# A change to a kernel

A Trainium2 kernel in raw Bass. Each change is traced through the code before it is run; then its result is given, and at the end why.

## The inputs

From the reference program:

~~~python
D_MODEL = 1024
BATCH = 1
SEQ = 512
DEPTH = 2
DEC_BATCH = 8
DEC_SEQ = 16
PAST_LEN = 512
CHUNK = 64
Q_BLOCK = 128
MIX_DIM = D_MODEL
D_FF = 2816
FFN_RES = 0.5
EPS = 1e-6
MLA_HEADS = 8
MLA_NOPE = 64
MLA_ROPE = 32
MLA_V = 64
MLA_Q_LORA = 256
MLA_KV_LORA = 128
ROPE_THETA = 10000.0
MLA_SCALE = (MLA_NOPE + MLA_ROPE) ** -0.5
ML_HEADS = 4
ML_DK = 64
ML_DV = 64
ML_CONV = 4
HG_HEADS = 4
HG_DK = 64
HG_DV = 64
SPLIT_SIZES = (MLA_Q_LORA, MLA_KV_LORA, MLA_ROPE,
               2 * ML_HEADS * ML_DK, ML_HEADS * ML_DV, ML_HEADS * ML_DV, ML_HEADS, ML_HEADS,
               HG_HEADS * HG_DK, HG_HEADS * HG_DK, HG_HEADS * HG_DV, HG_HEADS * HG_DV)
IN_DIM = sum(SPLIT_SIZES)
kernel_name = 'hybrid_stream_mla_mlstm_hgrn2_step'
~~~

The reference program's inputs, by name, type and shape:

~~~text
x_prompt: float32 [1, 512, 1024]
x_sample: float32 [8, 16, 1024]
cache_ckv: float32 [2, 8, 512, 128]
cache_kpe: float32 [2, 8, 512, 32]
state_mlstm_c: float32 [2, 8, 4, 64, 64]
state_mlstm_n: float32 [2, 8, 4, 64]
state_mlstm_m: float32 [2, 8, 4]
state_mlstm_conv: float32 [2, 8, 3, 512]
state_hgrn: float32 [2, 8, 4, 64, 64]
ln_gains: float32 [2, 6, 1024]
w_ffn_in: float32 [2, 2, 1024, 5632]
w_ffn_out: float32 [2, 2, 2816, 1024]
w_in: float32 [2, 1024, 2472]
w_out: float32 [2, 1024, 1024]
mla_q_norm: float32 [2, 256]
mla_kv_norm: float32 [2, 128]
mla_w_uq: float32 [2, 256, 768]
mla_w_uk: float32 [2, 128, 8, 64]
mla_w_uv: float32 [2, 128, 8, 64]
ml_conv_w: float32 [2, 4, 512]
ml_conv_b: float32 [2, 512]
ml_gate_bias: float32 [2, 2, 4]
hg_lb_raw: float32 [2, 256]
hg_norm: float32 [2, 64]
~~~

## The kernel

This version passes the check below. Parts that the changes do not touch are left out, as marked.

~~~python
from contextlib import ExitStack
import numpy as np
import concourse.bass as bass
from concourse import mybir
F32 = mybir.dt.float32
F32R = mybir.dt.float32r
U8 = mybir.dt.uint8
ACT = mybir.ActivationFunctionType
ALU = mybir.AluOpType
AX_X = mybir.AxisListType.X
P = 128
LAYERS, D, DFF = 2, 1024, 2816
TP, NSEQ, TS = 512, 8, 16
T = TP + NSEQ * TS
HALF = T // 2
KD = D // P
TILES = T // P
PT_ = TP // P
# ... lines 19 to 21 left out
H, NOPE, ROPE, QL, KVL = 8, 64, 32, 256, 128
QK = NOPE + ROPE
MLA_SCALE = float(QK) ** -0.5
MH, DK = 4, 64
# ... lines 26 to 33 left out
PROJ = FFN_UNITS
# ... lines 35 to 48 left out
NPC = len(PIECES)
READ = KD - 2
SPLIT_PRE = {0: 0, 1: NPC, 2: 2 * NPC + KD}
SPLIT_MIX = 2 * NPC
G_LN, G_Q, G_KV, G_CW, G_CB, G_END = 0, 48, 50, 51, 67, 71
# ... lines 54 to 91 left out
    def __init__(self, sem, per_layer, credit=0):
        self.sem, self.per_layer, self.credit = sem, per_layer, credit
    def nth(self, l, k):
        return self.sem, l * self.per_layer + (k + 1 + self.credit)
class Chain:
    def __init__(self, eng, sem):
        self.eng, self.sem, self.n = eng, sem, 0
    def link(self, ins):
        self.n += 1
        ins.then_inc(self.sem, 1)
        self.eng.wait_ge(self.sem, self.n)
def encoder(nc, A, O):
# ... lines 104 to 109 left out
    def event(name, per_layer, credit=0):
        return Event(sem(name), per_layer, credit)
    X = tile(ctx, "x", [P, KD, T])
    Y = tile(ctx, "y", [P, KD, T])
# ... lines 114 to 122 left out
    CNT = tile(ctx, "cnt", [P, 4, NSEQ * 3])
# ... lines 124 to 141 left out
    AT = tile(ctx, "at", [P, TILES, 2, 2, P])
    QK1 = tile(ctx, "qk1", [P, 2, T])
    SELG = tile(ctx, "selg", [P, 2, P])
    GB = tile(ctx, "gb", [P, 2, T])
    UB = tile(ctx, "ub", [P, 2, T])
    R = tile(ctx, "r", [P, T])
    IDENT = tile(ctx, "ident", [P, P])
    ONES = tile(ctx, "ones", [P, P])
    PAR = tile(ctx, "par", [P, LAYERS * G_END + 2 * LAYERS])
    GBIAS = tile(ctx, "gbias", [36, LAYERS])
    HGN = tile(ctx, "hgn", [P, LAYERS, DK])
    HB = tile(ctx, "hb", [P, LAYERS, 6])
    COLS = tile(ctx, "cols", [P, TILES + 1])
    RT, EPSC = COLS[:, 0:TILES], COLS[:, TILES:TILES + 1]
    SPIN = tile(ctx, "spin", [P, 1], F32R)
    PS = ctx.enter_context(nc.psum_tensor("ps", [P, 8, 512], F32))
    SY, SX = UB[:, 0, :], UB[:, 1, :]
    END_X, END_Y = (0, 6, 0, 6, 0), (4, 6, 0, 4, 6)
    psf = PS[:, :, :].rearrange("p b n -> p (b n)")
# ... lines 161 to 181 left out
    HGG = tile(s_hg, "hgg", [P, TILES, MH, DK])
# ... lines 183 to 190 left out
    EXTP = tile(s_ml, "extp", [P, 4, TP + 3])
    EXTS = tile(s_ml, "exts", [P, 4, NSEQ, TS + 3])
    MISC = tile(s_ml, "misc", [P, T])
    CQ = tile(s_mla, "cq", [P, 2, T])
    CKVT = tile(s_mla, "ckvt", [P, T])
    KPER = tile(s_mla, "kper", [P, T])
    WUQ = tile(s_mla, "wuq", [P, 2, H, P])
    WUK = tile(s_mla, "wuk", [P, H, NOPE])
    WUV = tile(s_mla, "wuv", [P, H * 64])
# ... lines 200 to 222 left out
    QPE = tile(s_w, "qpe", [P, NSEQ, H, TS])
    CTOK = tile(s_w, "ctok", [P, TILES, KVL])
    s_p = ExitStack()
    WUKT = tile(s_p, "wukt", [NOPE, H, P])
    QT = tile(s_p, "qt", [P, 2, T])
    KT = tile(s_p, "kt", [P, 2, TP])
    VM = tile(s_p, "vm", [P, PT_, H * 64])
    PB = tile(s_p, "pb", [P, 2, TP])
# ... lines 231 to 241 left out
    MX = tile(s_w, "mx", [P, 4, 4])
    s_w.close()
    ROPET, SWAP, PAIR, KPT = UB[NOPE:P, 0, :], UB[0:QK, 1, 0:P], UB[NOPE:P, 1, P:P + ROPE], GB
    SC, DROP = PB[0:NSEQ * 3, 0, :], KPER[0:MH, :]
# ... lines 246 to 272 left out
    drained = sem("drained")
# ... lines 274 to 283 left out
    xl_ready = event("xl_ready", 3 * NPC + KD)
# ... lines 285 to 290 left out
    hl_ready = event("hl_ready", n_h, 2)
    mla_in = sem("mla_in")
# ... lines 293 to 299 stand in the diff
    v_ps, v_sb = event("v_ps", PT_), event("v_sb", PT_)
    qk_ps, qk_sb, q_ready = event("qk_ps", 2 * H), event("qk_sb", 2 * H), event("q_ready", 2 * H)
# ... lines 302 to 304 left out
    s_ps, nm_sb, exp_sb = event("s_ps", NT), event("nm_sb", NT), event("exp_sb", NT)
    t_ps, pt_sb = event("t_ps", NT), event("pt_sb", NT)
    pv_ps, on_sb = event("pv_ps", NT), event("on_sb", NT)
    ot_ps, o_sb = event("ot_ps", H // 2), event("o_sb", H // 2)
    cache_in = [sem(f"cache_in{c}") for c in range(CBUF)]
    pn_zero, kn_sb = event("pn_zero", 1), event("kn_sb", 1)
    ct_ps, ct_sb = event("ct_ps", NSEQ), event("ct_sb", NSEQ)
    ss_ps, snm_sb, sexp_sb = event("ss_ps", NSEQ), event("snm_sb", NSEQ), event("sexp_sb", NSEQ)
    sp_sb, spt_ps, spt_sb = event("sp_sb", NSEQ), event("spt_ps", NSEQ), event("spt_sb", NSEQ)
    spv_ps, ol_sb = event("spv_ps", NSEQ), event("ol_sb", NSEQ)
    uo_ps, mla_done = event("uo_ps", 1), event("mla_done", 1)
# ... lines 316 to 318 left out
    cnt_sb = event("cnt_sb", 1)
    cs_ps, cn_ps, cn_sb = event("cs_ps", 1), event("cn_ps", 1), event("cn_sb", 1)
    ext_sb, conv_sb, csilu_sb = event("ext_sb", 1), event("conv_sb", 2), event("csilu_sb", 2)
# ... lines 322 to 327 left out
        event(n, TILES) for n in ("nb_ps", "mk_ps", "wexp_sb", "wt_sb", "kw_sb"))
# ... lines 329 to 334 left out
        event(n, 1) for n in ("za_sb", "zl_sb", "zs_sb", "zk_sb", "zd_sb", "ze_sb", "bc_sb"))
    kk_sb, hd_sb, he_sb, hq_sb = event("kk_sb", 1), event("hd_sb", 7), event("he_sb", 7), event("hq_sb", 7)
# ... lines 337 to 340 left out
        event(n, TILES) for n in ("kdt_sb", "ho_ps", "hsq_sb", "hrs_sb", "hr_sb", "oo_sb"))
# ... lines 342 to 352 left out
    def unit(l, base, i, j):
        return l * UNITS + (base + j) + 2 * i
    def turn(l, base, i, j):
        return (l * (UNITS // 2) + (base // 2 + 1) + i) * LOAD_INC
    def gain(l, g):
        at = l * G_Q + g if g < G_Q else LAYERS * G_Q + l * NB_COLS + g - G_Q
        return PAR[:, at:at + 1]
    def held(eng):
        eng.sem_inc(passed, 1)
# ... lines 362 to 498 left out
    def _(pe):
# ... lines 500 to 588 left out
        def spin(out, n):
            for _ in range(n):
                pe.matmul(out, SPIN[:, 0:1].broadcast_to([P, P]), SPIN[:, 0:1].broadcast_to([P, 512]),
                          start=True, stop=True)
# ... lines 593 to 653 left out
        def proj(l):
# ... lines 655 to 659 left out
            for i in range(2):
                for j in range(2):
                    begin(unit(l, PROJ + 6, i, j))
                    if i == 0 and j == 0:
                        for t in range(TILES):
# ... lines 665 to 733 stand in the diff
                if n < NLEV - 1:
                    pe.wait_ge(*hq_sb.nth(l, n))
# ... lines 736 to 749 left out
        def head_queries(l, h, half):
            if h:
                pe.wait_ge(*q_ready.nth(l, 2 * (h - 1) + half))
                pe.wait_ge(*qk_sb.nth(l, 2 * (h - 1) + half))
            for c in range(2):
                mm = pe.matmul(PS[:, half, 0:HALF], WUQ[:, c, h, :], CQ[:, c, half * HALF:(half + 1) * HALF],
                               start=c == 0, stop=c == 1)
            mm.then_inc(qk_ps.sem, 1)
        def pair_keys(l, pair):
            if pair:
                pe.wait_ge(*ql_sb.nth(l, 2 * pair - 1))
            pe.matmul(PS[:, 2, :], WUK[:, 2 * pair:2 * pair + 2, :].rearrange("p h d -> p (h d)"), CKVT[:, 0:TP],
                      start=True, stop=True).then_inc(keys_ps.sem, 1)
# ... lines 763 to 843 left out
        def stream_transpose(l, b):
# ... lines 845 to 853 left out
            pe.transpose(PS[:, 3, 0:P], PNEW[:, b, :], IDENT[:, :]).then_inc(spt_ps.sem, 1)
        def stream_values(l, b):
            pe.wait_ge(*spt_sb.nth(l, min(b + 1, NSEQ - 1)))
            for k in range(5):
                keys = CC[b % CBUF][:, k, :] if k < 4 else CTOK[:, PT_, :]
                mm = pe.matmul(latent_out(), keys, SPT[:, b % 2, k * P:(k + 1) * P],
                               start=k == 0, stop=k == 4)
# ... lines 861 to 871 stand in the diff
            for n in range(NT):
                h, i = divmod(n, PT_)
                if i == 1 and h + 1 < H:
                    head_queries(l, h + 1, 1)
# ... lines 876 to 894 left out
            pe.wait_ge(*exp_sb.nth(l, NT - 1))
            held(pe)
            spin(PS[:, 4, :], 3)
            pair_output(l, H // 2 - 1)
            pe.wait_ge(*kn_sb.nth(l, 0))
            stream_scores(l, 0)
            level_step(l, 0)
            stream_keys(l, 1)
            stream_rope_keys(l, 1)
            level_step(l, 1)
# ... lines 905 to 1114 left out
    def over(ap, n):
        return ap.unsqueeze(1).broadcast_to([ap.shape[0], n, ap.shape[1]])
    def two(ap):
        if len(ap.shape) == 3:
            return ap.rearrange("p a (h t) -> p (a h) t", h=2)
        return ap.rearrange("p (h t) -> p h t", h=2)
# ... lines 1121 to 1129 left out
    def _(act):
        chain = Chain(act, act_chain)
        def run(out, in_, func, **kw):
            return nc.scalar.activation(out, in_, func, **kw)
        def logarithms():
            nc.scalar.preload_act_table_set("natural_log_exp_and_others")
# ... lines 1136 to 1247 left out
        def square_x(l, c, pre):
            if c >= 3:
                act.wait_ge(*pre_added.nth(l, ADD * pre + c - 3))
            run(GB[:, c % 2, :] if c else SX, X[:, c, :], ACT.Square).then_inc(sq_ready.sem, 1)
        def high_of_x(l, pre, residual, n):
            c, cut = PIECES[n]
            if residual is not None:
                act.wait_ge(*x_ready.nth(residual[0], NPC * residual[1] + n))
            run(XH[:, c, cut], X[:, c, cut], ACT.Copy, scale=gain(l, 16 * pre + c)).then_inc(xh_ready.sem, 1)
            if cut.stop == T:
                square_x(l, c, pre)
        def proj(l):
            for n in range(PROJ_UNITS):
# ... lines 1261 to 1280 stand in the diff
                if n == 4:
                    act.wait_ge(*zd_sb.nth(l, 0))
# ... lines 1283 to 1313 stand in the diff
                    act.wait_ge(*s_ps.nth(l, PT_ * (h - 1) - 1))
                    act.wait_ge(*ql_ps.nth(l, h - 2))
                run(QT[0:NOPE, h % 2, half * HALF:(half + 1) * HALF], PS[0:NOPE, half, 0:HALF], ACT.Copy,
                    scale=MLA_SCALE).then_inc(qk_sb.sem, 1)
            def head_keys(h):
# ... lines 1319 to 1321 left out
                run(KT[0:NOPE, h % 2, :], PS[64 * (h % 2):64 * (h % 2) + 64, 2, :], ACT.Copy).then_inc(kt_sb.sem, 1)
# ... lines 1323 to 1327 left out
            def probabilities(n):
# ... lines 1329 to 1332 left out
                run(PB[:, n % 2, 0:(i + 1) * P], PS[:, 3 + n % 2, 0:(i + 1) * P], ACT.Exp,
                    bias=MX[:, n % 4, 1:2], accum_out=MX[:, n % 4, 2:3]).then_inc(exp_sb.sem, 1)
# ... lines 1335 to 1343 left out
            def gates_in():
                act.wait_ge(stored, l * (16 * LAYER_STORES) + 16 * 4)
                run(R[0:MH, :], MISC[32:32 + MH, :], ACT.Identity, bias=GBIAS[32:36, l:l + 1])
                run(GB[0:MH, 0, :], MISC[0:MH, :], ACT.Identity, bias=GBIAS[0:4, l:l + 1]).then_inc(ga_sb.sem, 1)
            def gates_log():
                act.wait_ge(*gab_sb.nth(l, 0))
                chain.link(run(GB[0:MH, 1, :], GB[0:MH, 1, :], ACT.Exp, scale=-1.0))
                run(GB[0:MH, 1, :], GB[0:MH, 1, :], ACT.Ln, bias=ONES[0:MH, 0:1]).then_inc(gl_sb.sem, 1)
            def first_tap(c):
                if c == 0:
                    act.wait_ge(*ext_sb.nth(l, 0))
                w, b = gain(l, G_CW + c), gain(l, G_CB + c)
                run(QKC[:, c, 0:TP], EXTP[:, c, 0:TP], ACT.Identity, scale=w, bias=b)
                run(QKC[:, c, TP:T].rearrange("p (b t) -> p b t", t=TS), EXTS[:, c, :, 0:TS], ACT.Identity,
                    scale=w, bias=b).then_inc(tap_sb.sem, 1)
            def gates_exp():
# ... lines 1360 to 1365 left out
                run(UB[0:MH, 0, :], UB[0:MH, 0, :], ACT.Exp).then_inc(ge_sb.sem, 1)
            def gate_columns():
                act.wait_ge(*gt_ps.nth(l, 0))
                run(GT[:, :, :].rearrange("p t g -> p (t g)"), psf[:, 0:T], ACT.Copy)
                run(DGB[:, :, :].rearrange("p h n -> p (h n)"), PS[:, 1, 256:280], ACT.Copy).then_inc(gt_sb.sem, 1)
            for half in range(2):
# ... lines 1372 to 1377 stand in the diff
            latent_queries(0)
            transposed(0)
            for n in range(NT):
# ... lines 1381 to 1393 left out
                if i == 2:
                    if h + 2 < H:
# ... lines 1396 to 1403 stand in the diff
                    gates_log()
                if n in (2, 5, 6, 8):
                    first_tap((2, 5, 6, 8).index(n))
# ... lines 1407 to 1410 left out
            def stream_keys(b):
# ... lines 1412 to 1415 left out
                run(KPT[0:ROPE, b % 2, 0:PAST], PS[0:ROPE, 1, :], ACT.Copy).then_inc(ct_sb.sem, 1)
            def stream_exp(b):
# ... lines 1418 to 1420 left out
                run(SP[:, b % 2, :], psf[:, 4 * 512:4 * 512 + PAST + TS], ACT.Exp,
                    bias=MX[:, b % 2, 1:2], accum_out=MX[:, b % 2, 2:3]).then_inc(sexp_sb.sem, 1)
            def stream_transposed(b):
# ... lines 1424 to 1426 left out
                run(SPT[:, b % 2, :], psf[:, 1024:1024 + T], ACT.Copy).then_inc(spt_sb.sem, 1)
            act.wait_ge(stored, l * (16 * LAYER_STORES) + 16 * 6)
            stream_keys(0)
            run(KN[:, :], KPER[NOPE:QK, TP:T], ACT.Copy).then_inc(kn_sb.sem, 1)
# ... lines 1431 to 1435 left out
            for b in range(NSEQ):
# ... lines 1437 to 1444 left out
                if b == 0:
                    act.wait_ge(ml_in, (l + 1) * 64)
                    run(MASKR[:, :, :], MASK[:, :, :], ACT.Copy)
                    run(IDR[:, :], IDENT[:, :], ACT.Copy).then_inc(mr_sb.sem, 1)
                if b == 4:
                    act.wait_ge(*conv_sb.nth(l, 1))
                    run(QE[:, :, :], BC[:, :, :], ACT.Exp)
                if b == 5:
                    act.wait_ge(*kd_sb.nth(l, 0))
# ... lines 1454 to 1459 stand in the diff
            act.wait_ge(*uo_ps.nth(l, 0))
            run(Y[:, 0:4, TP:T], PS[:, 3, :].rearrange("p (c t) -> p c t", t=P), ACT.Copy).then_inc(mla_done.sem, 1)
        def decays(l, n):
            act.wait_ge(*hd_sb.nth(l, n))
            w = TP if n < 3 else T
            run(DD[n % 2][:, :, 0:w], DD[n % 2][:, :, 0:w], ACT.Exp).then_inc(he_sb.sem, 1)
        def recurrent(l):
# ... lines 1467 to 1473 left out
            def keys(t):
# ... lines 1475 to 1477 left out
                run(KDT[:, t % 2, :], PS[:, 3, 0:256], ACT.Copy).then_inc(kdt_sb.sem, 1)
            def inverse_rms(t):
                act.wait_ge(*ho_ps.nth(l, t))
                run(OSQ[:, :, :].rearrange("p h v -> p (h v)"), HOUT, ACT.Square).then_inc(hsq_sb.sem, 1)
# ... lines 1482 to 1565 left out
    def _(dve):
        chain = Chain(dve, dve_chain)
        V = nc.vector
# ... lines 1569 to 1600 left out
        def down(l, base, add):
            def step(i, j):
# ... lines 1603 to 1605 left out
                ins = V.tensor_tensor(y, ps, y, ALU.add) if add else V.tensor_copy(y, ps)
# ... lines 1607 to 1614 left out
        def last_half(l, stage, h):
# ... lines 1616 to 1621 left out
            else:
                y = Y[:, KD - 1, h * HALF:(h + 1) * HALF]
                ins = V.tensor_tensor(y, PS[:, 4 + h, 0:HALF], y, ALU.add)
# ... lines 1625 to 1702 left out
        def hgrn_sums(l):
            dve.wait_ge(*ze_sb.nth(l, 0))
            chain.link(V.tensor_tensor(ZA, ZL, ZE, ALU.add))
            for g in range(2):
                for at in (*range(0, TP, P), *range(TP, T, TS)):
                    w = P if at < TP else TS
                    ins = V.tensor_tensor_scan(HF[:, g, at:at + w], ONES[:, 0:w], ZA[:, g, at:at + w], 0.0,
                                               ALU.mult, ALU.add)
            ins.then_inc(bc_sb.sem, 1)
        def output_gate(l):
# ... lines 1713 to 1718 stand in the diff
                j = n % 2
                b = 4 * j
                if 2 <= n < PROJ_UNITS - 1:
                    split_lo(l, PROJ + n - j, 0, j + 1)
# ... lines 1723 to 1728 stand in the diff
                    chain.link(V.tensor_copy(RT[:, :], PS[:, 3, 0:TILES]))
                four = PS[:, b:b + 4, 0:HALF].rearrange("p (c h) t -> p c h t", h=2)
                tokens = psf[:, b * 512:b * 512 + 1280].rearrange("p (t n) -> p t n", n=256)
                r_both = two(R[:, :]).unsqueeze(1).broadcast_to([P, 2, 2, HALF])
                r_token = RT[:, :].unsqueeze(2).broadcast_to([P, TILES, 256])
                if n < 3:
                    out = (HQ, HF, CQ)[n][:, :, :].rearrange("p c (h t) -> p c h t", h=2)
                    ins = V.tensor_tensor(out, four, r_both, ALU.mult)
                elif n == 3:
                    V.tensor_tensor(two(CKVT[:, :]), PS[:, b:b + 2, 0:HALF], two(R[:, :]), ALU.mult)
                    ins = V.tensor_tensor(two(MISC[:, :]), PS[:, b + 2:b + 4, 0:HALF], two(R[:, :]), ALU.mult)
                elif n in (4, 5):
                    for part in range(2):
# ... lines 1742 to 1744 left out
                        ins = V.tensor_tensor(EXTS[:, c, :, 3:3 + TS],
                                              PS[:, q + 1, TP - HALF:HALF].rearrange("p (b t) -> p b t", t=TS),
                                              R[:, TP:T].rearrange("p (b t) -> p b t", t=TS), ALU.mult)
                elif n == 6:
                    ins = V.tensor_tensor(VA[:, :, :, 0:DK],
                                          tokens.rearrange("p t (h v) -> p t h v", v=DK),
                                          RT[:, :].unsqueeze(2).unsqueeze(3).broadcast_to([P, TILES, MH, DK]), ALU.mult)
                elif n == 7:
                    ins = V.tensor_tensor(OG[:, :, :], tokens, r_token, ALU.mult)
                else:
                    out = (HI, HGG)[n - 8][:, :, :, :].rearrange("p t h v -> p t (h v)")
                    ins = V.tensor_tensor(out, tokens, r_token, ALU.mult)
                ins.then_inc(drained, 1)
# ... lines 1758 to 1789 stand in the diff
                    dve.wait_ge(*s_ps.nth(l, PT_ * (h - 1) - 1))
                    dve.wait_ge(*ql_ps.nth(l, h - 2))
                V.scalar_tensor_tensor(out=QT[NOPE:P, h % 2, half * HALF:(half + 1) * HALF],
                                       in0=PS[NOPE:P, half, 0:HALF], scalar=MLA_SCALE,
                                       in1=ROPET[:, half * HALF:(half + 1) * HALF],
                                       op0=ALU.mult, op1=ALU.mult).then_inc(q_ready.sem, 1)
# ... lines 1796 to 1803 left out
            def normalise(n):
# ... lines 1805 to 1809 left out
                V.tensor_scalar(Y[:, h // 2, at:at + 64], out, MX[:, n % 4, 3:4], None, ALU.mult).then_inc(on_sb.sem, 1)
# ... lines 1811 to 1862 left out
            def gate_exponents():
# ... lines 1864 to 1867 left out
                V.tensor_scalar(UB[0:MH, 1, :], g, -1.0, None, ALU.mult).then_inc(gd_sb.sem, 1)
            def tap_of(tap, c):
                dve.wait_ge(*tap_sb.nth(l, c))
                w = gain(l, G_CW + 4 * tap + c)
                V.scalar_tensor_tensor(out=QKC[:, c, 0:TP], in0=EXTP[:, c, tap:tap + TP], scalar=w,
                                       in1=QKC[:, c, 0:TP], op0=ALU.mult, op1=ALU.add)
                out = QKC[:, c, TP:T].rearrange("p (b t) -> p b t", t=TS)
                ins = V.scalar_tensor_tensor(out=out, in0=EXTS[:, c, :, tap:tap + TS], scalar=w, in1=out,
                                             op0=ALU.mult, op1=ALU.add)
                if tap == 3 and c >= 2:
# ... lines 1878 to 1888 stand in the diff
                    gate_forget()
                if n == 9:
# ... lines 1891 to 1910 left out
                if n == NT - 3:
                    V.memset(KPT[ROPE:64, :, 0:PAST], 0.0)
# ... lines 1913 to 1921 stand in the diff
                    .then_inc(snm_sb.sem, 1)
            def stream_output(b):
                dve.wait_ge(*spv_ps.nth(l, b))
                V.tensor_copy(OLAT[:, :, b * TS:(b + 1) * TS],
                              latent_out().rearrange("p (h t) -> p h t", t=TS)).then_inc(ol_sb.sem, 1)
            dve.wait_ge(*pn_zero.nth(l, 0))
            def stream_normalise(b):
                dve.wait_ge(*sexp_sb.nth(l, b))
                chain.link(V.reciprocal(MX[:, b % 2, 3:4], MX[:, b % 2, 2:3]))
                V.tensor_scalar(PNEW[:, b, b * TS:(b + 1) * TS], SP[:, b % 2, PAST:PAST + TS], MX[:, b % 2, 3:4],
                                None, ALU.mult)
# ... lines 1933 to 1942 left out
            for b in range(NSEQ):
# ... lines 1944 to 1955 left out
                if b == 6:
                    dve.wait_ge(*qe_sb.nth(l, 0))
# ... lines 1958 to 1963 stand in the diff
                dve.wait_ge(*kk_sb.nth(l, 0))
            if n >= 2:
                dve.wait_ge(*lv_ps.nth(l, level_end(n - 2) - 1))
            left, right = halves_of(LEVELS[n])
            q, e = QKL[n % 2], DD[n % 2]
            V.tensor_tensor(left(q), left(KK), left(e), ALU.mult)
            V.tensor_tensor(right(q), right(HQ), right(e), ALU.mult).then_inc(hq_sb.sem, 1)
        def recurrent(l):
            dve.wait_ge(*gt_sb.nth(l, 0))
            def weights(t):
# ... lines 1974 to 1977 left out
                for e in range(2):
                    ins = V.scalar_tensor_tensor(out=WT[:, t % 2, e:4:2, :],
# ... lines 1980 to 2006 left out
            def mlstm_state(t):
# ... lines 2008 to 2010 left out
                for h in range(MH):
                    rows, cols = slice(64 * (h % 2), 64 * (h % 2) + 64), slice(AUG * (h % 2), AUG * (h % 2) + AUG)
                    ins = V.scalar_tensor_tensor(out=CST[rows, h // 2, cols], in0=CST[rows, h // 2, cols],
# ... lines 2014 to 2020 left out
            def hgrn_state(t):
                for h in range(MH):
                    rows, cols = slice(64 * (h % 2), 64 * (h % 2) + 64), slice(DK * (h % 2), DK * (h % 2) + DK)
                    ins = V.scalar_tensor_tensor(out=ST[rows, h // 2, cols], in0=ST[rows, h // 2, cols],
# ... lines 2025 to 2052 left out
            for half in range(2):
                rows, cols = slice(64 * half, 64 * half + 64), slice(AUG * half, AUG * half + AUG)
                css = CSS[rows, :, :, cols].rearrange("p g (k b) a -> p (g k) b a", k=2)
                ins = V.tensor_tensor(css, css, PS[rows, 0:4, 0:4 * AUG].rearrange("p k (b a) -> p k b a", a=AUG), ALU.add)
# ... lines 2057 to 2063 left out
        def wout(l):
# ... lines 2065 to 2068 left out
            for half in range(2):
# ... lines 2070 to 2072 left out
                ins = V.tensor_tensor(ss, ss, new, ALU.add)
# ... lines 2074 to 2123 left out
        V.scalar_tensor_tensor(out=HB[:, 1, 0:4].rearrange("p (a b) -> p a b", b=2), in0=LB[:, 0:2, :], scalar=0.0,
                               in1=LB[:, 2:4, :], op0=ALU.min, op1=ALU.subtract).then_inc(dve_setup, 1)
# ... lines 2126 to 2140 left out
    def _(pool):
        chain = Chain(pool, pool_chain)
        G = nc.gpsimd
# ... lines 2144 to 2172 left out
        def mla(l):
# ... lines 2174 to 2179 left out
            G.memset(KPER[0:NOPE, :], 0.0).then_inc(kper_zero.sem, 1)
# ... lines 2181 to 2192 left out
            pool.wait_ge(drained, unit(l, PROJ, 0, 6) + 3)
            held(pool)
            G.memset(EXTP[:, :, 0:3], 0.0)
            G.memset(VA[:, :, :, DK:AUG], 1.0).then_inc(ext_zero.sem, 1)
            pool.wait_ge(*bc_sb.nth(l, 0))
            for b in range(2):
# ... lines 2199 to 2214 stand in the diff
            G.memset(AT[:, :, :, :, :], 0.0).then_inc(ml_zero.sem, 1)
            pool.wait_ge(*cn_sb.nth(l, 0))
            held(pool)
            pool.dma_start(O["p_conv"][l, 0], Y[0:3, 2, 0:512]).then_inc(cn_stored, 16)
            pool.dma_start(O["s_conv"][l].rearrange("b r n -> (b r) n"), Y[0:24, 3, 0:512]).then_inc(cn_stored, 16)
            pool.wait_ge(*ml_zero.nth(l, 1))
            pool.wait_ge(*tok_sb.nth(l, 0))
            ktok = R[:, 0:TILES * ROPE].rearrange("p (t c) -> p t c", c=ROPE)
            store(O["p_ckv"][l, 0].rearrange("(t p) c -> p t c", p=P), CTOK[:, 0:PT_, :])
            store(O["s_ckv"][l].rearrange("b t c -> (b t) c"), CTOK[:, PT_, :])
            store(O["p_kpe"][l, 0].rearrange("(t p) c -> p t c", p=P), ktok[:, 0:PT_, :])
            store(O["s_kpe"][l].rearrange("b t c -> (b t) c"), ktok[:, PT_, :])
            for h in (2, 4):
# ... lines 2228 to 2233 stand in the diff
            pool.wait_ge(*pv_ps.nth(l, NT - 1))
            held(pool)
            G.memset(PNEW[:, :, :], 0.0).then_inc(pn_zero.sem, 1)
            cache(2)
            for b in range(3, NSEQ):
                if b >= CBUF:
                    if b <= CBUF + 2:
                        pool.wait_ge(*hq_sb.nth(l, b - 2))
                        held(pool)
# ... lines 2243 to 2249 left out
            for cut, w in ((slice(0, TP), P), (slice(TP, T), TS)):
                b = BC[:, :, cut].rearrange("p g (n t) -> p g n t", t=w)
                ins = G.tensor_tensor(KDF[:, :, cut].rearrange("p g (n t) -> p g n t", t=w),
                                      b[..., w - 1:w].broadcast_to(list(b.shape)), b, ALU.subtract)
            ins.then_inc(kd_sb.sem, 1)
        def distances(l, n):
            h = LEVELS[n]
            if n >= 2:
                pool.wait_ge(*hq_sb.nth(l, n - 2))
            left, right = halves_of(h)
            lb, rb = left(BC), right(BC)
            ref = lb[..., h - 1:h].broadcast_to(list(lb.shape))
            G.tensor_tensor(left(DD[n % 2]), ref, lb, ALU.subtract)
            G.tensor_tensor(right(DD[n % 2]), rb, ref, ALU.subtract).then_inc(hd_sb.sem, 1)
# ... lines 2264 to 2321 left out
def kernel(**inputs):
# ... lines 2323 to 2327 left out
    arrays, ins, outs = {}, {}, {}
    for name, a in [(n, _np.ascontiguousarray(inputs[n])) for n in _INS] + list(shape_constants().items()):
        arrays[f"in_{name}_dram"] = a
        ins[name] = nc.dram_tensor(f"in_{name}_dram", a.shape, _mybir.dt.from_np(a.dtype), kind="ExternalInput").ap()
# ... lines 2332 to 2337 left out
~~~

## The check

Each version is built for the chip and then run in the instruction-level simulator with its race detector on. The run must end, and the outputs must be finite and agree with the reference within bounds. A version can fail by a data race, a semaphore race, a deadlock, NaN or inf, wrong values, a read of memory that it has not written, or a refusal by the build. The simulator fills memory that was never written with NaN and refuses most reads of bytes that still belong to an earlier tile.

## Change 1, to the kernel above

~~~diff
--- before.py
+++ after.py
@@ -293,7 +293,7 @@
     wukt_ps, wukt_sb = event("wukt_ps", 1), event("wukt_sb", 1)
     proj_sb = event("proj_sb", 2)
     rt_ps = event("rt_ps", 1)
-    mla_sq, mla_ms, mla_r = event("mla_sq", 1), event("mla_ms", 1), event("mla_r", 1)
+    mla_sq, mla_ms, mla_r = event("mla_sq", 1), event("mla_ms", 2), event("mla_r", 2)
     cq_ready, kswap_ps, kpe_ready = event("cq_ready", 1), event("kswap_ps", 1), event("kpe_ready", 1)
     kper_zero, kt_rope = event("kper_zero", 1), event("kt_rope", 1)
     tok_ps, tok_sb = event("tok_ps", 1), event("tok_sb", 1)
@@ -665,69 +665,84 @@
                             mm = pe.matmul(PS[:, 3, t:t + 1], R[0:1, t * P:(t + 1) * P], ONES[0:1, 0:1],
                                            start=True, stop=True)
                         mm.then_inc(rt_ps.sem, 1)
+                    if i == 1:
+                        norm_sums(l, j)
                     for t in range(TILES):
+                        if i == 0 and j == 1 and t in (0, 2):
+                            swapped_keys(l, 1 - t // 2)
                         out = PS[:, 4 * j + t // 2, (t % 2) * 256:(t % 2) * 256 + 256]
                         for k in range(KD):
                             xh, xl = XH[:, k, t * P:(t + 1) * P], XL[:, k, t * P:(t + 1) * P]
                             mm = three(out, xh, xl, WH[:, j, k * 256:(k + 1) * 256],
                                        WL[:, j, k * 256:(k + 1) * 256], k == 0, k == KD - 1)
                     mm.then_inc(unit_done, 1)
-            pe.wait_ge(drained, unit(l, PROJ, 0, 9) + 3)
+        def swapped_keys(l, h):
+            if h == 1:
+                pe.wait_ge(mla_in, (l + 1) * 96)
+            else:
+                pe.wait_ge(drained, unit(l, PROJ, 0, 6) + 3)
+            held(pe)
+            mm = pe.matmul(PS[:, 3 + 4 * h, 0:HALF], SWAP, MISC[0:QK, h * HALF:(h + 1) * HALF], start=True, stop=True)
+            if h == 0:
+                mm.then_inc(kswap_ps.sem, 1)
+        def norm_sums(l, j):
+            if j == 0:
+                pe.wait_ge(*mla_sq.nth(l, 0))
+                pe.wait_ge(*kpe_ready.nth(l, 0))
+                for h in range(2):
+                    for c in range(2):
+                        mm = pe.matmul(PS[:, 3 + 4 * h, 0:HALF], ONES[:, :], GB[:, c, h * HALF:(h + 1) * HALF],
+                                       start=c == 0, stop=c == 1)
+            else:
+                pe.wait_ge(*mla_r.nth(l, 0))
+                for h in range(2):
+                    mm = pe.matmul(PS[:, 3 + 4 * h, 0:HALF], ONES[:, :], R[:, h * HALF:(h + 1) * HALF],
+                                   start=True, stop=True)
+            mm.then_inc(mla_ms.sem, 1)
         def wout(l):
             for n in range(OUT_UNITS - 1):
                 wide_unit(l, unit(l, WOUT, n // 2, n % 2), n % 2, SPLIT_MIX if n == 0 else None)
             last_unit(l, 1, unit(l, WOUT, 1, 1), KD, 256, 2, XH, XL)
         def mla_prep(l):
-            pe.wait_ge(mla_in, (l + 1) * 96)
+            pe.wait_ge(drained, unit(l, PROJ, 0, 8) + 3)
+            pe.wait_ge(*cq_ready.nth(l, 0))
+            for half in range(2):
+                head_queries(l, 0, half)
+            pair_keys(l, 0)
+            pe.wait_ge(*kper_zero.nth(l, 0))
             held(pe)
+            for t in range(TILES):
+                pe.transpose(PS[:, 7, t * QK:(t + 1) * QK], KPER[0:QK, t * P:(t + 1) * P], IDENT[0:QK, 0:QK])
+            pe.wait_ge(drained, unit(l, PROJ, 0, 9) + 3)
             for h in range(H):
-                mm = pe.transpose(PS[0:NOPE, h // 4, (h % 4) * P:(h % 4) * P + P], WUK[:, h, :], IDENT[:, :])
+                mm = pe.transpose(PS[0:NOPE, 3 + h // 4, (h % 4) * P:(h % 4) * P + P], WUK[:, h, :], IDENT[:, :])
             mm.then_inc(wukt_ps.sem, 1)
-            pe.wait_ge(*mla_sq.nth(l, 0))
-            for h in range(2):
-                cut = slice(h * HALF, (h + 1) * HALF)
-                for c in range(2):
-                    pe.matmul(PS[:, 2 + h, 0:HALF], ONES[:, :], GB[:, c, cut], start=c == 0, stop=c == 1)
-            for h in range(2):
-                mm = pe.matmul(PS[:, 4 + h, 0:HALF], ONES[:, :], R[:, h * HALF:(h + 1) * HALF],
-                               start=True, stop=True)
-            mm.then_inc(mla_ms.sem, 1)
-            for h in range(2):
-                mm = pe.matmul(PS[:, 6 + h, 0:HALF], SWAP, MISC[0:QK, h * HALF:(h + 1) * HALF],
-                               start=True, stop=True)
-            mm.then_inc(kswap_ps.sem, 1)
-            pe.wait_ge(*mla_r.nth(l, 0))
+            for t in range(TILES):
+                mm = pe.transpose(psf[:, 5 * 512 + t * P:5 * 512 + (t + 1) * P], CKVT[:, t * P:(t + 1) * P], IDENT[:, :])
+            mm.then_inc(tok_ps.sem, 1)
+            for t in range(PT_):
+                if t == 0:
+                    pe.wait_ge(*wukt_sb.nth(l, 0))
+                if t == 2:
+                    pe.wait_ge(*tok_sb.nth(l, 0))
+                pe.matmul(PS[:, 3 + t, :], CKVT[:, t * P:(t + 1) * P], WUV[:, :], start=True, stop=True)\
+                    .then_inc(v_ps.sem, 1)
             pe.wait_ge(level_in, (l + 1) * 64)
             held(pe)
             for c in range(4):
-                mm = pe.transpose(PS[:, 4, c * 24:(c + 1) * 24], SC[:, c * P:(c + 1) * P], IDENT[0:24, 0:24])
+                mm = pe.transpose(PS[:, 7, c * 24:(c + 1) * 24], SC[:, c * P:(c + 1) * P], IDENT[0:24, 0:24])
             mm.then_inc(cs_ps.sem, 1)
-            for c in range(4):
-                pe.transpose(PS[0:3, 2, c * P:(c + 1) * P], EXTP[:, c, TP:TP + 3], IDENT[:, :])
+            for half in range(2):
+                pe.wait_ge(*q_ready.nth(l, half))
+                pe.wait_ge(*qk_sb.nth(l, half))
             pe.wait_ge(*cnt_sb.nth(l, 0))
             for c in range(4):
-                mm = pe.transpose(PS[0:24, 3, c * P:(c + 1) * P], CNT[:, c, :], IDENT[:, :])
+                pe.transpose(PS[0:3, 0, c * P:(c + 1) * P], EXTP[:, c, TP:TP + 3], IDENT[:, :])
+            for c in range(4):
+                mm = pe.transpose(PS[0:24, 1, c * P:(c + 1) * P], CNT[:, c, :], IDENT[:, :])
             mm.then_inc(cn_ps.sem, 1)
-            spin(PS[:, 5, :], 3)
-            pe.wait_ge(*cq_ready.nth(l, 0))
-            pe.wait_ge(*kpe_ready.nth(l, 0))
-            pe.wait_ge(*kper_zero.nth(l, 0))
-            for t in range(TILES):
-                pe.transpose(psf[:, 6 * 512 + t * P:6 * 512 + (t + 1) * P], CKVT[:, t * P:(t + 1) * P], IDENT[:, :])
-            for t in range(TILES):
-                mm = pe.transpose(PS[:, 5, t * QK:(t + 1) * QK], KPER[0:QK, t * P:(t + 1) * P],
-                                  IDENT[0:QK, 0:QK])
-            mm.then_inc(tok_ps.sem, 1)
-            pe.wait_ge(*wukt_sb.nth(l, 0))
-            pe.wait_ge(*cn_sb.nth(l, 0))
-            for t in range(PT_):
-                pe.matmul(PS[:, t, :], CKVT[:, t * P:(t + 1) * P], WUV[:, :], start=True, stop=True)\
-                    .then_inc(v_ps.sem, 1)
+            pe.wait_ge(*v_sb.nth(l, PT_ - 1))
             pe.wait_ge(*ext_sb.nth(l, 0))
-            held(pe)
-            spin(PS[:, 4, :], 3)
-            pe.wait_ge(*v_sb.nth(l, PT_ - 1))
-            pe.wait_ge(*tok_sb.nth(l, 0))
         def level_step(l, m):
             n, t = LEVEL_STEPS[m]
             if t == 0:
@@ -861,11 +876,9 @@
             mm.then_inc(spv_ps.sem, 1)
         def mla(l):
             mla_prep(l)
-            for half in range(2):
-                head_queries(l, 0, half)
-            pair_keys(l, 0)
             attend_scores(l, 0)
             attend_scores(l, 1)
+            pe.wait_ge(*cn_sb.nth(l, 0))
             head_queries(l, 1, 0)
             head_latents(l, 0)
             attend_transpose(l, 0)
@@ -1261,20 +1274,31 @@
                 j = n % 2
                 if 2 <= n < PROJ_UNITS - 1:
                     split_hi(l, PROJ + n - j, 0, j + 1)
-                if n in (0, 9):
-                    act.wait_ge(drained, unit(l, PROJ, 0, n) + 3)
                 if n == 0:
+                    act.wait_ge(drained, unit(l, PROJ, 0, 0) + 3)
                     run(HQ[:, :, :], HQ[:, :, :], ACT.Silu).then_inc(proj_sb.sem, 1)
-                if n == 9:
-                    run(HGG[:, :, :, :], HGG[:, :, :, :], ACT.Silu).then_inc(proj_sb.sem, 1)
                 if n == 2:
                     logarithms()
                     act.wait_ge(*za_sb.nth(l, 0))
                     chain.link(run(ZA, ZA, ACT.Exp, scale=-1.0))
                     run(ZA, ZA, ACT.Ln, bias=ONES[:, 0:1]).then_inc(zl_sb.sem, 1)
+                if n == 6:
+                    act.wait_ge(*xl_ready.nth(l, SPLIT_PRE[1] + NPC - 1))
+                    act.wait_ge(drained, unit(l, PROJ, 0, 5) + 3)
+                    act.wait_ge(*rt_ps.nth(l, 0))
+                    run(GB[:, :, :], CQ[:, :, :], ACT.Square)
+                    run(R[:, :], CKVT[:, :], ACT.Square).then_inc(mla_sq.sem, 1)
                 if n == 8:
                     act.wait_ge(drained, unit(l, PROJ, 0, 7) + 3)
                     run(OG[:, :, :], OG[:, :, :], ACT.Exp, scale=-1.0).then_inc(oexp_sb.sem, 1)
+                if n >= 8:
+                    act.wait_ge(*mla_ms.nth(l, n - 8))
+                    r = GB[:, n - 8, :]
+                    for h in range(2):
+                        ins = run(r[:, h * HALF:(h + 1) * HALF], PS[:, 3 + 4 * h, 0:HALF], ACT.Ln, bias=EPSC[:, 0:1],
+                                  scale=1.0 / (QL, KVL)[n - 8])
+                    chain.link(ins)
+                    run(r, r, ACT.Exp, scale=-0.5).then_inc(mla_r.sem, 1)
                 if n == 3:
                     act.wait_ge(*zs_sb.nth(l, 0))
                     run(KK, KK, ACT.Exp).then_inc(zk_sb.sem, 1)
@@ -1283,31 +1307,6 @@
                     chain.link(run(ZE, ZE, ACT.Exp, scale=-1.0))
                     run(ZE, ZE, ACT.Ln, bias=ONES[:, 0:1]).then_inc(ze_sb.sem, 1)
         def mla(l):
-            logarithms()
-            act.wait_ge(drained, unit(l, PROJ, 0, 9) + 3)
-            act.wait_ge(*xl_ready.nth(l, SPLIT_PRE[1] + NPC - 1))
-            run(GB[:, :, :], CQ[:, :, :], ACT.Square)
-            run(R[:, :], CKVT[:, :], ACT.Square).then_inc(mla_sq.sem, 1)
-            act.wait_ge(*wukt_ps.nth(l, 0))
-            run(WUKT[:, :, :].rearrange("n (a h) c -> n a (h c)", a=2), PS[0:NOPE, 0:2, :], ACT.Copy)\
-                .then_inc(wukt_sb.sem, 1)
-            act.wait_ge(*mla_ms.nth(l, 0))
-            run(two(GB[:, 0, :]), PS[:, 2:4, 0:HALF], ACT.Ln, bias=EPSC[:, 0:1], scale=1.0 / QL)
-            chain.link(run(two(GB[:, 1, :]), PS[:, 4:6, 0:HALF], ACT.Ln, bias=EPSC[:, 0:1], scale=1.0 / KVL))
-            run(GB[:, :, :], GB[:, :, :], ACT.Exp, scale=-0.5).then_inc(mla_r.sem, 1)
-            for n in range(2):
-                decays(l, n)
-            act.wait_ge(*cn_ps.nth(l, 0))
-            run(Y[0:3, 2, 0:512], PS[0:3, 2, :], ACT.Copy)
-            run(Y[0:24, 3, 0:512], PS[0:24, 3, :], ACT.Copy).then_inc(cn_sb.sem, 1)
-            act.wait_ge(*tok_ps.nth(l, 0))
-            run(CTOK[:, :, :].rearrange("p t c -> p (t c)"), psf[:, 6 * 512:6 * 512 + T], ACT.Copy)
-            run(R[:, 0:TILES * ROPE].rearrange("p (t c) -> p t c", c=ROPE),
-                PS[:, 5, 0:TILES * QK].rearrange("p (t c) -> p t c", c=QK)[:, :, NOPE:QK], ACT.Copy)\
-                .then_inc(tok_sb.sem, 1)
-            for t in range(PT_):
-                act.wait_ge(*v_ps.nth(l, t))
-                run(VM[:, t, :], PS[:, t, :], ACT.Copy).then_inc(v_sb.sem, 1)
             def head_queries(h, half):
                 act.wait_ge(*qk_ps.nth(l, 2 * h + half))
                 if h >= 2:
@@ -1372,6 +1371,17 @@
                 head_queries(0, half)
             for h in range(2):
                 head_keys(h)
+            act.wait_ge(*wukt_ps.nth(l, 0))
+            run(WUKT[:, :, :].rearrange("n (a h) c -> n a (h c)", a=2), PS[0:NOPE, 3:5, :], ACT.Copy)\
+                .then_inc(wukt_sb.sem, 1)
+            act.wait_ge(*tok_ps.nth(l, 0))
+            run(R[:, 0:TILES * ROPE].rearrange("p (t c) -> p t c", c=ROPE),
+                PS[:, 7, 0:TILES * QK].rearrange("p (t c) -> p t c", c=QK)[:, :, NOPE:QK], ACT.Copy)
+            run(CTOK[:, :, :].rearrange("p t c -> p (t c)"), psf[:, 5 * 512:5 * 512 + T], ACT.Copy)\
+                .then_inc(tok_sb.sem, 1)
+            act.wait_ge(*cn_ps.nth(l, 0))
+            run(Y[0:3, 2, 0:512], PS[0:3, 0, :], ACT.Copy)
+            run(Y[0:24, 3, 0:512], PS[0:24, 1, :], ACT.Copy).then_inc(cn_sb.sem, 1)
             probabilities(0)
             head_queries(1, 0)
             probabilities(1)
@@ -1396,8 +1406,8 @@
                         head_queries(h + 2, 0)
                     if h % 2 and h + 2 < H:
                         head_keys(h + 2)
-                if n in (13, 21):
-                    decays(l, 2 if n == 13 else 3)
+                if n in (0, 3, 13, 21):
+                    decays(l, (0, 3, 13, 21).index(n))
                 if n == 1:
                     gates_in()
                 if n == 4:
@@ -1454,6 +1464,8 @@
                     run(KDF[:, :, :], KDF[:, :, :], ACT.Exp)
                     run(EBL[:, :, 0:PT_], BC[:, :, ENDS_P], ACT.Exp)
                     run(EBL[:, :, PT_:12], BC[:, :, ENDS_S], ACT.Exp).then_inc(qe_sb.sem, 1)
+            act.wait_ge(drained, unit(l, PROJ, 0, 9) + 3)
+            run(HGG[:, :, :, :], HGG[:, :, :, :], ACT.Silu).then_inc(proj_sb.sem, 1)
             for k in range(2):
                 run(QKC[:, k:4:2, :], QKC[:, k:4:2, :], ACT.Silu).then_inc(csilu_sb.sem, 1)
             logarithms()
@@ -1713,6 +1725,29 @@
             dve.wait_ge(*oexp_sb.nth(l, 0))
             chain.link(V.tensor_scalar(OG[:, :, :], OG[:, :, :], 1.0, None, ALU.add))
             chain.link(V.reciprocal(OG[:, :, :], OG[:, :, :]))
+        def rotated_keys(l):
+            R_, S_ = slice(NOPE, QK), slice(QK, P)
+            dve.wait_ge(mla_in, (l + 1) * 96)
+            heads = WUQ[:, :, :, :].rearrange("p c h q -> p (c h) q")
+            V.tensor_copy(heads[:, :, QK:QK + 16], heads[:, :, NOPE + 16:QK])
+            V.tensor_copy(heads[:, :, QK + 16:P], heads[:, :, NOPE:NOPE + 16])
+            dve.wait_ge(*kswap_ps.nth(l, 0))
+            chain.link(V.tensor_tensor(KPER[R_, :], MISC[R_, :], UB[R_, 0, :], ALU.mult))
+            for h in range(2):
+                cut = slice(h * HALF, (h + 1) * HALF)
+                ins = V.tensor_tensor(MISC[R_, cut], PS[S_, 3 + 4 * h, 0:HALF], UB[S_, 0, cut], ALU.mult)
+            chain.link(ins)
+            V.tensor_tensor(KPER[S_, :], KPER[R_, :], MISC[R_, :], ALU.add)
+            chain.link(V.tensor_tensor(KPER[R_, :], KPER[R_, :], MISC[R_, :], ALU.add))
+            dve.sem_inc(kpe_ready.sem, 1)
+        def scaled_latents(l):
+            dve.wait_ge(*mla_r.nth(l, 0))
+            for c in range(2):
+                V.scalar_tensor_tensor(out=CQ[:, c, :], in0=CQ[:, c, :], scalar=gain(l, G_Q + c),
+                                       in1=GB[:, 0, :], op0=ALU.mult, op1=ALU.mult)
+            dve.wait_ge(*mla_r.nth(l, 1))
+            V.scalar_tensor_tensor(out=CKVT[:, :], in0=CKVT[:, :], scalar=gain(l, G_KV),
+                                   in1=GB[:, 1, :], op0=ALU.mult, op1=ALU.mult).then_inc(cq_ready.sem, 1)
         gate_steps = {8: output_gate, 1: hgrn_abs, 2: hgrn_log_sigmoids, 3: hgrn_difference, 5: hgrn_sums}
         def proj(l):
             for n in range(PROJ_UNITS):
@@ -1723,6 +1758,10 @@
                 if n == 0:
                     split_third_lo(l, PROJ, 1)
                     dve.wait_ge(*r_ready.nth(l, 3))
+                if n == 7:
+                    rotated_keys(l)
+                if n == 9:
+                    scaled_latents(l)
                 dve.wait_ge(unit_done, unit(l, PROJ, 0, n) + 3)
                 if n == 6:
                     dve.wait_ge(*rt_ps.nth(l, 0))
@@ -1758,32 +1797,6 @@
                 if n in gate_steps:
                     gate_steps[n](l)
         def mla(l):
-            R_, S_ = slice(NOPE, QK), slice(QK, P)
-            V.memset(QPE[ROPE:64, :, :, :], 0.0)
-            V.memset(QPE[64:P, :, :, :], 0.0)
-            V.tensor_copy(CNT[:, :, :].rearrange("p c (b r) -> p c b r", r=3), EXTS[:, :, :, TS:TS + 3])\
-                .then_inc(cnt_sb.sem, 1)
-            dve.wait_ge(mla_in, (l + 1) * 96)
-            heads = WUQ[:, :, :, :].rearrange("p c h q -> p (c h) q")
-            V.tensor_copy(heads[:, :, QK:QK + 16], heads[:, :, NOPE + 16:QK])
-            V.tensor_copy(heads[:, :, QK + 16:P], heads[:, :, NOPE:NOPE + 16])
-            dve.wait_ge(*kswap_ps.nth(l, 0))
-            chain.link(V.tensor_tensor(KPER[R_, :], MISC[R_, :], UB[R_, 0, :], ALU.mult))
-            chain.link(V.tensor_tensor(two(MISC[R_, :]), PS[S_, 6:8, 0:HALF], two(UB[S_, 0, :]), ALU.mult))
-            V.tensor_tensor(KPER[S_, :], KPER[R_, :], MISC[R_, :], ALU.add)
-            chain.link(V.tensor_tensor(KPER[R_, :], KPER[R_, :], MISC[R_, :], ALU.add))
-            dve.sem_inc(kpe_ready.sem, 1)
-            dve.wait_ge(*mla_r.nth(l, 0))
-            for c in range(2):
-                V.scalar_tensor_tensor(out=CQ[:, c, :], in0=CQ[:, c, :], scalar=gain(l, G_Q + c),
-                                       in1=GB[:, 0, :], op0=ALU.mult, op1=ALU.mult)
-            V.scalar_tensor_tensor(out=CKVT[:, :], in0=CKVT[:, :], scalar=gain(l, G_KV),
-                                   in1=GB[:, 1, :], op0=ALU.mult, op1=ALU.mult).then_inc(cq_ready.sem, 1)
-            dve.wait_ge(*cq_ready.nth(l, 0))
-            dve.wait_ge(*cs_ps.nth(l, 0))
-            held(dve)
-            V.tensor_copy(EXTS[:, :, :, 0:3],
-                          PS[:, 4, 0:96].rearrange("p (c b r) -> p c b r", c=4, r=3)).then_inc(ext_sb.sem, 1)
             def rotated(h, half):
                 dve.wait_ge(*qk_ps.nth(l, 2 * h + half))
                 if h >= 2:
@@ -1878,11 +1891,20 @@
                     ins.then_inc(conv_sb.sem, 1)
                 else:
                     chain.link(ins)
-            scaled(l, 0)
-            scaled(l, 1)
             for half in range(2):
                 rotated(0, half)
+            V.tensor_copy(CNT[:, :, :].rearrange("p c (b r) -> p c b r", r=3), EXTS[:, :, :, TS:TS + 3])\
+                .then_inc(cnt_sb.sem, 1)
+            for t in range(PT_):
+                dve.wait_ge(*v_ps.nth(l, t))
+                V.tensor_copy(VM[:, t, :], PS[:, 3 + t, :]).then_inc(v_sb.sem, 1)
+            dve.wait_ge(*cs_ps.nth(l, 0))
+            held(dve)
+            V.tensor_copy(EXTS[:, :, :, 0:3],
+                          PS[:, 7, 0:96].rearrange("p (c b r) -> p c b r", c=4, r=3)).then_inc(ext_sb.sem, 1)
             for n in range(NT):
+                if n in (4, 6):
+                    scaled(l, n // 2 - 2)
                 if n == 5:
                     gate_magnitude()
                 if n == 8:
@@ -1913,9 +1935,6 @@
                     V.memset(KPT[64:P, :, 0:PAST], 0.0)
             for n in range(NT - 3, NT):
                 normalise(n)
-            dve.wait_ge(*proj_sb.nth(l, 1))
-            gate = HGG[:, :, :, :].rearrange("p t h v -> p (t h) v")
-            V.tensor_tensor(gate, gate, over(HGN[:, l, :], TILES * MH), ALU.mult)
             def stream_maximum(b):
                 dve.wait_ge(*ss_ps.nth(l, b))
                 V.reduce_max(MX[:, b % 2, 1:2], psf[:, 4 * 512:4 * 512 + PAST + TS], AX_X, negate=True)\
@@ -1958,6 +1977,9 @@
                     V.tensor_tensor(KDF[:, :, :], KDF[:, :, :], KK[:, :, :], ALU.mult).then_inc(kd_sb.sem, 1)
             dve.wait_ge(*qe_sb.nth(l, 0))
             V.tensor_tensor(QE[:, :, :], QE[:, :, :], HQ[:, :, :], ALU.mult).then_inc(qe_sb.sem, 1)
+            dve.wait_ge(*proj_sb.nth(l, 1))
+            gate = HGG[:, :, :, :].rearrange("p t h v -> p (t h) v")
+            V.tensor_tensor(gate, gate, over(HGN[:, l, :], TILES * MH), ALU.mult)
         def scaled(l, n):
             dve.wait_ge(*he_sb.nth(l, n))
             if n == 0:
@@ -2199,16 +2221,17 @@
                 cache(b)
             pool.wait_ge(unit_done, unit(l, PROJ, 0, 9) + 3)
             held(pool)
-            distances(l, 0)
-            distances(l, 1)
             pool.wait_ge(*kpe_ready.nth(l, 0))
             pool.wait_ge(*kk_sb.nth(l, 0))
             pool.wait_ge(*ext_zero.nth(l, 0))
-            pool.wait_ge(*hd_sb.nth(l, 1))
-            held(pool)
             for j in range(2):
                 ins = G.tensor_copy(KT[NOPE:P, j, :], KPER[NOPE:P, 0:TP])
             ins.then_inc(kt_rope.sem, 1)
+            pool.wait_ge(*kt_rope.nth(l, 0))
+            held(pool)
+            distances(l, 0)
+            distances(l, 1)
+            pool.wait_ge(*hd_sb.nth(l, 1))
             pool.wait_ge(*kt_rope.nth(l, 0))
             held(pool)
             G.memset(G3[:, :], 0.0).then_inc(ml_zero.sem, 1)
@@ -2228,6 +2251,9 @@
                 pool.wait_ge(*qk_sb.nth(l, 2 * h + 1))
                 held(pool)
                 distances(l, h // 2 + 1)
+            held(pool)
+            G.memset(QPE[ROPE:64, :, :, :], 0.0)
+            G.memset(QPE[64:P, :, :, :], 0.0)
             pool.wait_ge(*gd_sb.nth(l, 0))
             store(O["p_m"][l, 0].rearrange("(h a) -> h a", a=1), GB[0:MH, 0, TP - 1:TP])
             store(O["s_m"][l].rearrange("b (h a) -> h b a", a=1), GB[0:MH, 0, ENDS_S].unsqueeze(2))
~~~

### Trace

1. Hunks in order.
- Events: `mla_ms` and `mla_r` go to 2 per layer.
- PE `proj`: `swapped_keys` in unit n=7 (banks 7, 3); `norm_sums` in units 8, 9 (banks 3, 7); final `drained` wait removed.
- PE `mla_prep`: queries to banks 0-1, keys to bank 2, KPER transposes to bank 7, WUK to 3-4, CKVT to 5-6, V to 3-6, SC to 7, conv to 0-1; spins removed.
- PE `mla`: new `cn_sb` wait.
- ACT `proj`: squares into GB and R at n=6; Ln/Exp at n=8, 9; HGG Silu leaves.
- ACT `mla`: preparation removed; copies re-added after `head_keys`; `decays` 0, 1 at n=0, 3; Silu at the end.
- DVE: `rotated_keys` at n=7, `scaled_latents` at n=9; CNT, VM, EXTS copies; `scaled` at n=4, 6; gate product later.
- POOL: KT copy before `distances`; QPE memsets arrive.

2. Counts. `unit(l, PROJ, 0, n) + 3` is met by unit n's increment. `mla_ms` gets one increment per `norm_sums` call, 2 per layer; `mla_r` one at n=8 and one at n=9. `nth(l,k)` gives 1, 2, then 3, 4. Both agree with the events.

3. Cycle in `proj`? PE unit 7 needs `mla_in` and drained 6, then gives `kswap_ps`. DVE n=7 gives `kpe_ready`. PE unit 8 needs `mla_sq` (ACT n=6: drained 5 and `rt_ps`, which PE raises at the start of unit 6) and `kpe_ready`. ACT n=8 needs drained 7 and `mla_ms` 1, and gives `mla_r` 1. PE unit 9 waits for it and gives `mla_ms` 2. DVE n=9 follows `output_gate`. Each link points backward. The waits inside `begin` and `split_hi` are left out.

4. Banks in `proj`. Token units write `4*j + t//2`: banks 0-2 or 4-6.
- Bank 7 at unit 7, t=0: last read by the drain of unit 5; `begin` is left out.
- Bank 3 at t=2: it holds RT until DVE n=6 copies it; `pe.wait_ge(drained, unit(l, PROJ, 0, 6) + 3)` follows that chained copy.
- `norm_sums(0)` overwrites both banks after `kpe_ready`, raised behind the chained reads. `norm_sums(1)` waits for `mla_r` 1, which lies behind `chain.link(ins)` on the Ln.
- The two accumulation groups sit in different banks and run one after the other.

5. R overwritten at ACT n=6: `run(R[:, :], CKVT[:, :], ACT.Square)`. Drains n≤5 read R and are covered by drained 5. Drains n≥6 read RT only. The PE read `R[0:1, ...]` is covered by `rt_ps`. No reader of the old R remains.

6. GB. The squares are read by `norm_sums(0)`. ACT overwrites `GB[:,0]` after `mla_ms` 1, which sits on the last of the four matmuls. The Trainium skill, "TensorE: Matmul & The Clock Gate", states that matmuls start and end in program order, so that increment covers all four. CQ scaling waits for `mla_r` 1, and so follows the Square reading CQ. CKVT scaling follows `mla_r` 2, after the R matmul.

7. Legality. `tensor_tensor(MISC[R_, cut], PS[S_, ...], UB[S_, 0, cut])` has one PSUM input and one SBUF input, both from partition 96. The DVE copy `VM[:, t, :]` from `PS[:, 3 + t, :]` is 512 wide on both sides. The KPER transposes fill 5×96 = 480 columns of bank 7. `psf[2560:3200]` covers bank 5 and 128 columns of bank 6, and no 128 block crosses a bank.

8. `mla_prep`, bank by bank.
- Banks 0-2 follow drained 8.
- Bank 7: ACT's Ln read precedes `mla_r` 2, which precedes `cq_ready`.
- Banks 3-6 follow drained 9 and `cq_ready`.
- V at t=0 (bank 3) and t=1 (bank 4) follow `wukt_sb`; t=2, 3 (banks 5, 6) follow `tok_sb`.
- SC transposes into bank 7 come after the `tok_sb` wait. That increment sits on the CTOK copy, while the bank-7 reader is the ACT instruction before it. The Trainium skill, "PSUM — Partial Sum Buffer", calls the ScalarE queue strict FIFO, and the pair shares one signal; this link is the thinnest on PSUM.
- ACT reads bank 7 only after `tok_ps`, when banks 5-7 are fully written. PE writes bank 3 after ACT has finished banks 3-4, and DVE reads bank 3+t while PE writes 4+t, a different bank.
- Conv transposes into banks 0-1 follow `q_ready` and `qk_sb` for both halves. `head_queries(l, 1, 0)` follows the new `cn_sb` wait, and half 1 comes later on PE.
- The scores in banks 3-4 follow `v_sb` 4 and `ext_sb`.

9. Cycle in `mla`? ACT order: queries, keys, `wukt_ps`, `tok_ps`, `cn_ps`, probabilities. PE gives `wukt_ps` and `tok_ps` without needing ACT's work in `mla`. `cn_ps` needs `cnt_sb`, which DVE raises after `rotated(0, ·)`, needing `qk_ps` only for h=0. DVE then waits for `v_ps` and `cs_ps`, both raised before PE's `cnt_sb` wait. The waits of `head_keys` are left out; POOL's `kt_rope` needs only `unit_done` 9, `kpe_ready`, `kk_sb` and `ext_zero`. No loop forms.

10. Decays. `scaled(l,0)` runs at DVE n=4 and needs `he_sb` 1 (ACT n=0). `scaled(l,1)` at n=6 needs ACT n=3. POOL's `distances(l,2)` waits for `hq_sb` 1. POOL first waits for `cn_sb` and `tok_sb`, both early. `gates_in` at ACT n=1 waits for four stores, which need `tok_sb` and `ml_zero`, behind `hd_sb` 2; `distances` 0 and 1 need none of ACT's work in `mla`. `decays(l,0)` at n=0 therefore blocks nothing. Whether DD, QKL, AT or G3 share bytes is set in lines left out.

11. R after `tok_sb`. ACT writes `ktok` into R after `tok_ps`, later than the R matmul on PE. `gates_in` overwrites R and GB only after the stores, and so after `cq_ready`.

12. MISC and UB. `swapped_keys` reads `MISC[0:QK]`, drained at n=3, and SWAP after `mla_in` = 96(l+1). DVE writes `MISC[R_]` after `kswap_ps`, raised by the later matmul (h=0), which covers h=1. `KPER[0:NOPE]` is POOL's memset, disjoint from partitions 64-127. When POOL issues the `mla_in` loads is in lines 2174-2192, left out.

13. EXTS and CNT. The CNT copy reads columns 16-18; the later copy writes columns 0-2. They are disjoint.

14. QPE memsets. The POOL writes cover partitions 32-127 and carry no increment of their own. The next printed POOL increment is `pn_zero`, behind `held(pool)`. PE's stream work reaches `pn_zero` through DVE only; `stream_scores(l, 0)` waits for `kn_sb`, which ACT raises after `stored` reaches 6 stores. Stores 5 and 6 are issued after the memsets on the POOL queue, but a DMA issue is not shown to wait for memset completion. The reader of QPE and the body of `store` are left out, so the printed lines neither close this nor show a race.

15. Gate. The Silu follows drained 9; the DVE product follows `proj_sb` 2. ACT reaches the Silu before `uo_ps`, so it does not wait on DVE's tail. The Silu now sits beside the other Silu calls, before `logarithms()`. The reader of HGG is left out, as is how it is ordered after this unsignalled product.

16. Weighing. No printed line gives a certain fault. Possible ones, in order met: the bank-7 reuse, then the QPE memsets, both data races. The riskiest printed access is the SC transpose into bank 7, closed by `pe.wait_ge(*tok_sb.nth(l, 0))` at t=2. The forecast is a pass, with a data race as the main alternative.

Verdict before the run: it passes the check (chance of passing: 57 in 100).

### Result

The version failed with a data race.

~~~text
RaceCondition: Serialization hazard (Pool instruction with Q7 core 2 writing SBUF partitions 32-47 then Pool instruction with Q7 core 0 writing SBUF partitions 32-47): the earlier instruction is Pool instruction #73 and engine Pool is only synchronized with Pool instructions through #63 when the current instruction issues; two Q7 cores both reading, or both writing, the same 16 SBUF partitions at the same time can corrupt data and hang the Pool engine (seen on trn2 hardware). Make the Pool engine wait for the earlier instruction's completion before it issues the current one.
Earlier instruction:
I-17834 :  PL TensorTensor out=[dt.float32@dd1_set+8:[[1280, 128], [16, 80], [1, 8]]] in=[dt.float32@hf_set+8:[[1280, 128], [16, 80], [1, 8]], dt.float32@hf_set+7:[[1280, 128], [16, 80], [0, 8]]] op=AluOpType.subtract  update:S[hd_sb]++1
Current instruction:
I-17836 :  PL Memset out=[dt.float32@qpe_set+32768:[[1024, 32], [1, 1024]]] mode=Const constant=0 
~~~

## Trying a fix

The message names Pool #73, the second `tensor_tensor` of `distances(l, 3)`: it writes `DD[1]` on 128 partitions from partition 0, so core 2 has partitions 32-47, and raises `hd_sb`. The current instruction is `G.memset(QPE[ROPE:64, :, :, :], 0.0)`, whose operand starts at partition 32, so core 0 has 32-47. Pool is synchronized only through #63. `held(pool)` between them waits for nothing; the moved memsets set this off. A repair needs a wait for the fourth `hd_sb` increment, `hd_sb.nth(l, 3)`. The same slip follows: the second memset has core 0 on partitions 64-79, while `G.memset(PNEW[:, :, :], 0.0)` has core 4 there, and the wait for `pv_ps` covers no QPE memset. `chain.link` on the last memset mends that before the stores, so that `stored` also orders later readers behind it.

~~~diff
--- before.py
+++ after.py
@@ -2252,7 +2252,8 @@
                 held(pool)
                 distances(l, h // 2 + 1)
+            pool.wait_ge(*hd_sb.nth(l, 3))
             held(pool)
             G.memset(QPE[ROPE:64, :, :, :], 0.0)
-            G.memset(QPE[64:P, :, :, :], 0.0)
+            chain.link(G.memset(QPE[64:P, :, :, :], 0.0))
             pool.wait_ge(*gd_sb.nth(l, 0))
             store(O["p_m"][l, 0].rearrange("(h a) -> h a", a=1), GB[0:MH, 0, TP - 1:TP])
~~~

`hd_sb.nth(l, 3)` asks for 7l + 4, which `distances(l, 3)` itself supplies, so Pool cannot block on another engine there. The chain wait likewise needs only Pool's own memset and puts both QPE memsets before the stores and the PNEW memset. The two QPE ranges are disjoint in partitions. Risks are in left-out lines: bytes that QPE shares, its other readers and writers, and a later fault of this large change hidden so far. A pass is likelier than not. Chance of passing: 75 in 100.

The patched version passed the check.

The run confirms the two waits together: the fault is cured, and the patch also guards the PNEW memset, which no run tested alone; nor was the patched version run on a chip. Beyond the order that the hazard needs, it gives up only POOL's freedom to go on to its `gd_sb` wait and stores while the last QPE memset runs. That `stored` orders later readers of QPE is a guess, since the body of `store` and the reader of QPE are left out.

## Why change 1 failed

The deciding rule comes from the message and from the Trainium skill, "GPSIMD Engine Reference": consecutive Pool instructions are no barrier between Q7 cores, and two cores must not both write the same 16 partitions at once. Before the change DVE ran these memsets, so `distances` had no such neighbour. On trn2 the overlap has been seen to corrupt data and hang the engine; whether the two meet depends on timing.

The trace in hindsight. Step 14 reached the memsets but looked only forward, at the reader of QPE: "The POOL writes cover partitions 32-127 and carry no increment of their own." It never set them against the POOL instruction before them, did not ask whether neighbours on different tiles need an order, and never opened `held`.

The printed code showed the habit: the original waits for its own `hd_sb.nth(l, 1)` before the `KT[NOPE:P, j, :]` copies, and for `kt_rope` after them. The memsets also start above partition 0 and had no such wait.

Step 16 wrongly called the bank-7 reuse the riskiest printed access; the patched version keeps it unchanged and passes. Its "No printed line gives a certain fault" and its forecast of a pass were false too: the subtract, `held` and the memset are all printed. The missing increment of step 14 is supplied in the patched version by `chain.link`, whose wait stands before the stores. Whether that gap was itself a race for the reader of QPE was not run alone. The `mla_ms` and `mla_r` counts of step 2 recount correctly.

To carry over. When a compute instruction moves onto POOL, check it against the POOL compute instructions before and after it, even on different tiles. The cores are counted from each operand's start partition, so different start partitions can put two cores on the same 16 partitions. Where both would read or both would write them, look for a wait that covers the earlier one's completion before the later one issues. A bare `sem_inc` such as `held` is not that wait.
